# A change to a kernel

A Trainium2 kernel in raw Bass. Each change is traced through the code before it is run; then its result is given, and at the end why.

## The inputs

From the reference program:

~~~python
D_MODEL = 2048
BATCH = 1
SEQ = 256
DEPTH = 1
DEC_BATCH = 8
DEC_SEQ = 4
PAST_LEN = 2048
PAGE_SIZE = 128
RET_HEADS = 4
RET_DK = 256
RET_DV = 512
RET_CHUNK = 128
ROPE_BASE = 10000.0
RET_QK = RET_HEADS * RET_DK
RET_V = RET_HEADS * RET_DV
RWKV_HEADS = 16
RWKV_N = 64
RWKV_W = RWKV_HEADS * RWKV_N
DECAY_LORA = 64
AAA_LORA = 64
GATE_LORA = 160
SHIFT_W = 3 * RWKV_W + DECAY_LORA + AAA_LORA + GATE_LORA
D_FF = 5632
NORM_EPS = 1e-6
GN_EPS_RET = 1e-6
GN_EPS_RWKV = 64e-5
PROJ_W = 2 * RET_QK + 2 * RET_V + SHIFT_W + 2 * D_MODEL
Z_SPLITS = (RET_QK, 2 * RET_QK, 2 * RET_QK + RET_V, 2 * RET_QK + 2 * RET_V,
            2 * RET_QK + 2 * RET_V + SHIFT_W, 2 * RET_QK + 2 * RET_V + SHIFT_W + D_MODEL)
S_SPLITS = (RWKV_W, 2 * RWKV_W, 3 * RWKV_W, 3 * RWKV_W + DECAY_LORA, 3 * RWKV_W + DECAY_LORA + AAA_LORA)
kernel_name = "retention_rwkv7_gated_macaron_step"
_drawn_inputs = setup_inputs
def setup_inputs(seed: int = 0) -> dict:
    key = jax.random.key(seed)
    ks = jax.random.split(key, 32)
    f32 = jnp.float32
    L = DEPTH
    D = D_MODEL
    def nrm(k, shape, s):
        return jax.random.normal(k, shape, f32) * s
    return {
        "x_prompt": nrm(ks[0], (BATCH, SEQ, D), 1.0),
        "x_sample": nrm(ks[1], (DEC_BATCH, DEC_SEQ, D), 1.0),
        "state_ret": nrm(ks[2], (L, DEC_BATCH, RET_HEADS, RET_DK, RET_DV), 0.3),
        "state_rwkv": nrm(ks[3], (L, DEC_BATCH, RWKV_HEADS, RWKV_N, RWKV_N), 0.3),
        "state_shift": nrm(ks[4], (L, DEC_BATCH, SHIFT_W), 1.0),
        "norm_ffn1": 1.0 + nrm(ks[5], (L, D), 0.05),
        "ffn1_w_gu": nrm(ks[6], (L, D, 2 * D_FF), D ** -0.5),
        "ffn1_w_down": nrm(ks[7], (L, D_FF, D), D_FF ** -0.5),
        "norm_mix": 1.0 + nrm(ks[8], (L, D), 0.05),
        "w_in": nrm(ks[9], (L, D, PROJ_W), D ** -0.5),
        "w_ret_o": nrm(ks[10], (L, RET_V, D), RET_V ** -0.5),
        "rwkv_mu": jax.random.uniform(ks[11], (L, SHIFT_W), f32),
        "rwkv_w0": jax.random.uniform(ks[12], (L, RWKV_W), f32, -4.0, 0.0),
        "rwkv_w_up": nrm(ks[13], (L, DECAY_LORA, RWKV_W), 0.5 * DECAY_LORA ** -0.5),
        "rwkv_a0": nrm(ks[14], (L, RWKV_W), 0.5),
        "rwkv_a_up": nrm(ks[15], (L, AAA_LORA, RWKV_W), AAA_LORA ** -0.5),
        "rwkv_g_up": nrm(ks[16], (L, GATE_LORA, RWKV_W), GATE_LORA ** -0.5),
        "rwkv_k_k": 0.85 + nrm(ks[17], (L, RWKV_W), 0.05),
        "rwkv_k_a": 1.0 + nrm(ks[18], (L, RWKV_W), 0.05),
        "rwkv_r_k": nrm(ks[19], (L, RWKV_HEADS, RWKV_N), 0.1),
        "rwkv_ln_w": 1.0 + nrm(ks[20], (L, RWKV_W), 0.05),
        "rwkv_ln_b": nrm(ks[21], (L, RWKV_W), 0.01),
        "w_rwkv_o": nrm(ks[22], (L, RWKV_W, D), RWKV_W ** -0.5),
        "w_out": nrm(ks[23], (L, D, D), D ** -0.5),
        "norm_ffn2": 1.0 + nrm(ks[24], (L, D), 0.05),
        "ffn2_w_gu": nrm(ks[25], (L, D, 2 * D_FF), D ** -0.5),
        "ffn2_w_down": nrm(ks[26], (L, D_FF, D), D_FF ** -0.5),
        "norm_final": 1.0 + nrm(ks[27], (D,), 0.05),
    }
def setup_inputs(seed=0):
    import zlib
    import numpy as np
    out = dict(_drawn_inputs(seed))
    spreads = {}
    factors = {'rwkv_ln_w': 4.606, 'rwkv_ln_b': 25.687, 'norm_ffn2': 3.068}
    for name, (base, spread) in spreads.items():
        noise = np.random.default_rng([zlib.crc32(name.encode()), seed]).standard_normal(out[name].shape)
        drawn = base * np.exp(spread * noise) if base else spread * noise
        out[name] = __import__('jax').numpy.asarray(drawn.astype(out[name].dtype))
    for name, factor in factors.items():
        out[name] = (out[name] * factor).astype(out[name].dtype)
    return out
~~~

## The kernel

This version passes the check below. Parts that the changes do not touch are left out, as marked.

~~~python
from contextlib import ExitStack
import numpy as np
import concourse.bass as bass
from concourse import mybir
F32, F32R = mybir.dt.float32, mybir.dt.float32r
ALU, ACT = mybir.AluOpType, mybir.ActivationFunctionType
P = 128
D = 2048
KT = D // P
FF = 5632
HALF = FF // 2
HT = HALF // P
SEQ, SB, ST = 256, 8, 4
NS = SB * ST
T = SEQ + NS
RH, DK, DV = 4, 256, 512
VT = DV // P
RW = 1024
PAIRS = RW // P
# ... lines 20 to 26 left out
PP = 3 * P + 8
C_W0, C_A0, C_KK, C_KA, C_RK, C_LNW, C_LNB, C_OKA = (3 * P + n for n in range(8))
# ... lines 29 to 31 left out
C_KD = C_QD + SB * NS
C_FOLD = C_KD + 4
LEVELS = (2, 4, 8, 16, 32)
# ... lines 35 to 37 left out
IDLE = 10
MIX_BLOCKS, MIX_PAIRS = 18, 10
GATE_PAIRS = 2 * D // (2 * P)
# ... lines 41 to 54 stand in the diff
    "gh", "upd0", "u_s", "u1", "upd1", "u2", "upd2", "u_s_turned", "u3", "upd3", "upd_s", "out", "out_s", "mean", "var")
RW_ACT = tuple(f"{n}0" for n in EACH_ACT) + ("eye",) + tuple(f"{n}1" for n in EACH_ACT) + ("nv_out",) + tuple(f"y_out{s}" for s in LEVELS) + (
    "h_out", "us_out", "y_out", "y_high", "y_square", "y_root")
RW_DVE = tuple(f"{n}{q}" for q in range(2) for n in EACH_DVE) + ("x1", "xt1") + tuple(
# ... lines 59 to 67 stand in the diff
def each(q):
    return tuple((f"rw_{n}{q}", w) for n, w in EACH_GAPS) + (("rw_" + RW_GAPS[q][0], RW_GAPS[q][1]),)
GAPS = tuple(("ret_" + n, w) for n, w in RET_GAPS) + each(0) + each(1) + tuple(("rw_" + n, w) for n, w in RW_GAPS[2:])
# ... lines 71 to 77 left out
def last_block(j):
    return 2 * j + 1 if j < 8 else 8 + j
def build(nc, d):
    with ExitStack() as ctx:
# ... lines 82 to 90 left out
        psum = ctx.enter_context(nc.psum_tensor("psum", [P, 8, 512], F32))
# ... lines 92 to 110 left out
        scale = sb("scale", [P, T])
# ... lines 112 to 121 left out
        zs = sb("zs", [P, 3, 2, 1 + SEQ + SB * (ST + 1)])
# ... lines 123 to 168 left out
        ksq_hi = sb("ksq_hi", [P, T], F32R, at=place[0])
        bc = sb("bc", [P, T])
        ksq_lo = sb("ksq_lo", [P, T], F32R, at=place[0])
        kc = sb("kc", [P, T])
        ksq = kc
# ... lines 174 to 198 left out
        scores = sb("scores", [P, 384 + NS])
# ... lines 200 to 222 left out
        pp2 = sb("pp", [P, 2, PP])
        s0_2 = sb("s0", [P, 2, SB, N])
        rkv2 = sb("rkv", [P, 2, 3, T])
        rkv = rkv2[:, 0]
# ... lines 227 to 245 left out
        used = sem("used")
        psum_free = [sem("psum_free0"), sem("psum_free1")]
        loaded, mix_loaded = sem("loaded"), sem("mix_loaded")
        spilled, x_back = sem("spilled"), sem("x_back")
# ... lines 250 to 269 left out
        ret_pe, ret_act, ret_dve = sem("ret_pe"), sem("ret_act"), sem("ret_dve")
        rw_pe, rw_act, rw_dve, rw_pool = sem("rw_pe"), sem("rw_act"), sem("rw_dve"), sem("rw_pool")
# ... lines 272 to 274 left out
        zs_used = sem("zs_used")
# ... lines 276 to 286 left out
        def at(steps, name, unit):
            return unit * len(steps) + (steps.index(name) + 1)
# ... lines 289 to 301 left out
            def do(self, ins, wait=True):
                ins.then_inc(self.s, 1)
                self.n += 1
                if wait:
                    self.eng.wait_ge(self.s, self.base + self.n)
# ... lines 307 to 323 left out
        for n in range(2):
            if n:
                lora_ph = phase(2, 2, 1)
                mix_ph = phase(MIX_BLOCKS, MIX_PAIRS, RH)
                gates_ph = phase(GATE_BLOCKS, GATE_PAIRS, 1)
                ret_o_ph = phase(4, 2, PAIRS // 2)
                rw_o_ph = phase(2, 2, PAIRS // 2)
                w_out_ph = phase(4, 2, 4)
# ... lines 332 to 338 left out
        def units_free_of_rwkv(eng, i):
            eng.wait_ge(rw_dve, i * len(RW_DVE) + len(RW_DVE))
# ... lines 341 to 357 left out
        def mixed_in(eng, i, pairs=MIX_PAIRS):
            for s in range(2):
                eng.wait_ge(psum_free[s], i * 5 + (mix_ph[1] // 2 + (pairs + 1 - s) // 2))
        block = ctx.enter_context(nc.Block())
        @block.sync
        def _(sp):
# ... lines 364 to 390 left out
            def store_gate(j):
                sp.wait_ge(gate_z_made, j + 1)
                sp.dma_start(d["gates"][j // PAIRS, j % PAIRS // 2, j % 2], gate_z[:, j % 2, :, :]).then_inc(gate_z_sent[j % 2], 16)
# ... lines 394 to 403 left out
            def load_gate(i, j, n):
                wait(sp, gate_used, i * 2 + (n * PAIRS + j - 1))
                sp.dma_start(gate_m[:, j, :, :], d["gates"][n, i, j]).then_inc(gate_back[j], 16)
# ... lines 407 to 425 left out
        def _(pe):
# ... lines 427 to 430 left out
            def pair(i, ph, j, g, nblk, nk, hi, lo, widths=(P, P), ready=None, halves=False, between=None, unit=8):
# ... lines 432 to 435 left out
                for jj in range(j, j + nblk):
# ... lines 437 to 453 left out
                    mm.then_inc(used, 1)
# ... lines 455 to 512 left out
            def piece(i, ph, n, q, hi=h_hi, lo=h_lo):
# ... lines 514 to 526 left out
                if q == PARTS - 1:
                    mm.then_inc(used, 1)
            def transpose(out, in_, n=P):
                return pe.transpose(out, in_, ident[0:n, 0:n])
            def retention(h, weave):
                def step(mm):
                    mm.then_inc(ret_pe, 1)
                def after(s, steps, name):
                    pe.wait_ge(s, at(steps, name, h))
# ... lines 536 to 539 left out
                wait(pe, rw_act, h * len(RW_ACT))
# ... lines 541 to 585 left out
                after(ret_act, RET_ACT, "o_s0")
                for m in range(VT):
                    out = psum[:, 4 + m // 2, (m % 2) * SEQ:(m % 2 + 1) * SEQ]
                    pe.matmul(out, v_tok[:, 0, m * P:(m + 1) * P], scores[:, 0:SEQ], start=(m % 2 == 0), stop=False,
                              skip_group_check=True)
                    mm = pe.matmul(out[:, P:SEQ], v_tok[:, 1, m * P:(m + 1) * P], scores[:, SEQ:384], start=False,
# ... lines 592 to 600 left out
                after(ret_act, RET_ACT, "state0")
                pe.sem_inc(parted, 1)
                pe.matmul(psum[0:NS, 6, :], scores[0:NS, 384:384 + NS], v_tok_s[:, :], start=True, stop=False,
                          skip_group_check=True)
                cross(1, 6)
                after(ret_act, RET_ACT, "state1")
# ... lines 607 to 611 left out
                after(ret_act, RET_ACT, "o_s1")
# ... lines 613 to 627 left out
            def rwkv(i, weave):
                def step(mm):
                    mm.then_inc(rw_pe, 1)
                def after(s, steps, name):
                    pe.wait_ge(s, at(steps, name, i))
                def mixed(q):
                    if q:
                        after(rw_dve, RW_DVE, "masked_s0")
                    after(rw_dve, RW_DVE, f"up_low{q}")
                    triple = ((up_hi, lora_hi), (up_hi, lora_lo), (up_lo, lora_hi))
                    for n, (up, low) in enumerate(triple):
                        for v, bank in ((halves[0], 4), (halves[1], 5)):
                            pe.matmul(psum[:, bank, 0:T], up[v, 0, :], low[v, 0, :], start=(n == 0), stop=(n == 2))
                    for n, (up, low) in enumerate(triple):
# ... lines 642 to 647 stand in the diff
                    weave(f"rw_kk_sum{q}")
                    weave(f"rw_kk_root{q}")
                    after(rw_dve, RW_DVE, f"rk_low{q}")
# ... lines 651 to 654 left out
                    src = [ar[:, q, 0], bc[:, :], kc[:, :], rkv2[:, q, 2]]
                    for n in (3, 2, 0, 1):
                        if n == 0:
                            after(rw_dve, RW_DVE, f"abk{q}")
# ... lines 659 to 667 left out
                    after(rw_act, RW_ACT, f"turned_s{q}")
                    after(rw_dve, RW_DVE, f"bonus{q}")
# ... lines 670 to 684 left out
                    after(rw_act, RW_ACT, f"turned_out{q}")
# ... lines 686 to 715 left out
                after(rw_act, RW_ACT, "eye")
                before = "x1", "xt1"
                for s in LEVELS:
                    after(rw_pool, RW_POOL, f"lm{s}")
                    after(rw_dve, RW_DVE, before[0])
                    if s == 2:
                        after(rw_act, RW_ACT, "nv_out")
# ... lines 723 to 894 left out
        def _(act):
            ch = Chain(act, act_chain)
            def split(n, first, cols=BLK):
                slot = first % 2
                act.wait_ge(raw_landed[slot], n * 8 + 16 * (first // 2 + 1))
                wait(act, used, n + (first - 1))
                act.activation(w_hi[:, slot, 0:cols], raw[:, slot, 0:cols], ACT.Copy).then_inc(hi_made, 2)
            def split_parts(n, first):
                slot = first % 2
                act.wait_ge(raw_landed[slot], n * 8 + 16 * (first // 2 + 1))
                wait(act, used, n + (first - 1))
# ... lines 906 to 910 left out
            def root(r):
                act.wait_ge(mean_made, r + 1)
                act.activation(scale[:, :], psum[:, 4, 0:T], ACT.Sqrt, bias=eps_c[:, 0:1]).then_inc(root_made, 1)
            def gain(r, k):
                hi = (h_hi, xg_hi, h_hi, x)[r]
                act.activation(hi[:, k, :], x[:, k, :], ACT.Copy, scale=gains[:, r, k:k + 1]).then_inc(gained, 1)
# ... lines 917 to 927 left out
            def first_square(pairs):
                for k in pairs:
                    act.activation(first_sq[:, 2 * k:2 * k + 2, :], x[:, 2 * k:2 * k + 2, :], ACT.Square).then_inc(first_squares, 1)
# ... lines 931 to 940 left out
            def feed(n):
                for f in range(2):
                    (b, g), (bd, _) = ffn[n][f]
                    done = (2 * n + f) * (HT // 2)
                    gates = done
# ... lines 946 to 948 left out
                    def up(i):
# ... lines 950 to 959 left out
                        if is_first(i) and f == 0:
                            if n == 0:
                                root_begins()
                            root(2 * n)
                            split(4, b)
                        act.wait_ge(gate_scaled, i + (gates + 1))
# ... lines 966 to 992 left out
            root(1)
            for k in range(KT):
                act.wait_ge(normed, k + 1)
# ... lines 996 to 1002 stand in the diff
                ch.do(act.activation(dst[0:w, 0:tiles, 1:1 + SEQ], psum[0:w, s:s + tiles, 0:SEQ], ACT.Copy), wait=False)
                sample = dst[0:w, 0:tiles, 1 + SEQ:].rearrange("p a (b t) -> p a b t", t=ST + 1)
                for a in range(tiles):
                    ins = act.activation(sample[:, a, :, 1:], psum[0:w, s + a, SEQ:T].rearrange("p (b t) -> p b t", t=ST),
                                         ACT.Copy)
                    if a < tiles - 1:
                        ch.do(ins, wait=False)
                ins.then_inc(psum_free[g % 2], 1)
            act.wait_ge(lora_shifted, 1)
            ch.do(act.activation(rkv[0:64, 0, :], rkv[0:64, 0, :], ACT.Tanh), wait=False)
            ch.do(act.activation(rkv[:, 1, :], rkv[:, 1, :], ACT.Sigmoid), wait=False)
            ch.do(act.activation(rkv[0:3 * GATE1, 2, :], rkv[0:3 * GATE1, 2, :], ACT.Sigmoid))
            ch.do(act.activation(lora_hi[:, :, :], rkv[:, 0:2, :], ACT.Copy), wait=False)
            act.activation(lora_3[:, :], rkv[0:3 * GATE1, 2, :], ACT.Copy).then_inc(lora_high, 1)
            act.wait_ge(mix_loaded, 16 * MIX_LOADS)
            act.activation(head_w[:, :], head_raw[:, :], ACT.Copy).then_inc(head_made, 1)
            def read_out(i, ph, j):
                if j in (3, 4) or ph is mix_ph and j < 3:
                    return
                b, g = ph
                act.wait_ge(used, i * MIX_BLOCKS + (b + last_block(j) + 1))
# ... lines 1024 to 1026 left out
                if j < 3:
                    return z_copy(zs[:, j], 2, g + j)
                elif j < 7:
                    ins = act.activation(vg[:, 0, 2 * (j - 5):2 * (j - 5) + 2, :], psum[:, s:s + 2, 0:T], ACT.Copy)
                elif j == 7:
# ... lines 1032 to 1035 left out
            def piece(i, ph, n, q):
                if q == 0:
                    split_parts(i * MIX_BLOCKS, ph[0] + n + 1)
                if q == PARTS - 1:
                    for j in range(MIX_PAIRS - 1):
                        if last_block(j) == n:
                            read_out(i, ph, j)
            def gates_piece(n, q):
# ... lines 1044 to 1046 left out
                if q == PARTS - 1 and n % 2 == 1:
                    j = n // 2
                    if j < 2:
                        act.wait_ge(zs_used, RH)
                    act.wait_ge(used, b + n + 1)
# ... lines 1052 to 1056 left out
            def retention(h, weave):
                def step(ins):
                    ins.then_inc(ret_act, 1)
                def after(s, steps, name):
                    act.wait_ge(s, at(steps, name, h))
                after(ret_pe, RET_PE, "turned")
                step(act.activation(v_tok[:, :, :], psum[:, 6:8, :], ACT.Copy))
                act.wait_ge(rc_landed, h * 16 + 16)
                for tt in range(2):
                    ins = act.activation(k_tok[:, tt, :], psum[:, 4, tt * 256:(tt + 1) * 256], ACT.Copy,
                                         scale=rc[:, C_KD + tt:C_KD + tt + 1])
                    step(ins) if tt else ch.do(ins, wait=False)
                ch.do(act.activation(v_3[:, :], psum[0:3 * NS, 5, :], ACT.Copy), wait=False)
                step(act.activation(v_tok_s[:, :], psum[0:NS, 5, :], ACT.Copy))
                read_out(h, mix_ph, MIX_PAIRS - 1)
                weave("ret_turned")
                after(ret_pe, RET_PE, "scores")
                ch.do(act.activation(k_s[:, :], psum[0:3 * NS, 4, 0:256], ACT.Copy, scale=rc[0:3 * NS, C_KD + 2:C_KD + 3]))
# ... lines 1075 to 1097 left out
                    send(bb)
                after(ret_dve, RET_DVE, "o_sample_back")
                after(ret_act, RET_ACT, "o_prompt_out")
# ... lines 1101 to 1111 stand in the diff
            def rwkv(i, weave, final=False):
                def step(ins):
                    ins.then_inc(rw_act, 1)
                def after(s, steps, name):
                    act.wait_ge(s, at(steps, name, i))
# ... lines 1117 to 1128 stand in the diff
                    ch.do(act.activation(decays[:, 0, :], csum[:, 0, :], ACT.Exp, scale=-KAPPA), wait=False)
                    ch.do(act.activation(decays[:, 1, :], csum[:, 0, :], ACT.Exp, scale=KAPPA), wait=False)
                    step(act.activation(decays[:, 2, :], csum[:, 1, :], ACT.Exp, scale=-KAPPA))
                    weave(f"rw_kk_sum{q}")
                    after(rw_dve, RW_DVE, f"kk_max{q}")
                    step(act.activation(kn[:, :], kn[:, :], ACT.Sqrt))
                    after(rw_dve, RW_DVE, f"rk{q}")
# ... lines 1136 to 1141 left out
                    after(rw_pe, RW_PE, f"turned{q}")
# ... lines 1143 to 1146 left out
                    if not q:
                        ch.do(act.activation(xm[:, :, :], eye[:, :].unsqueeze(1).broadcast_to([P, NB, CH]), ACT.Copy), wait=False)
                        step(act.activation(xt[:, 1:NB, :], eye[:, :].unsqueeze(1).broadcast_to([P, NB - 1, CH]), ACT.Copy))
                    if not q:
                        act.wait_ge(pp_landed[1], i * 32 + 32)
                        after(rw_dve, RW_DVE, "masked0")
                        step(act.activation(up_hi[:, :, :], pp2[:, 1, 0:3 * P].rearrange("p (a m) -> p a m", m=P), ACT.Copy))
# ... lines 1154 to 1157 left out
                ch.do(act.activation(nv[:, 1:NB, :].rearrange("p a b -> p (a b)"), psum[:, 4, :], ACT.Copy), wait=False)
# ... lines 1159 to 1172 left out
                ch.do(act.activation(hs[:, :, 1, :], ar[:, :, 1, SEQ:T], ACT.Copy), wait=False)
                after(rw_pe, RW_PE, "gh")
                ch.do(act.activation(hs[:, :, 0, :], psum[:, 6:8, 256:256 + NS], ACT.Copy), wait=False)
# ... lines 1176 to 1178 left out
                for q in range(2):
                    ins = act.activation(us[:, q, :, :].rearrange("p a (b t) -> p b a t", t=ST),
                                         psum[:, 7, 320 + 64 * q:384 + 64 * q].rearrange("p (b a t) -> p b a t", a=2, t=ST), ACT.Copy)
                    step(ins) if q else ch.do(ins, wait=False)
# ... lines 1183 to 1185 left out
                for h in range(2):
                    dst = ysb[:, :, 0:SEQ].rearrange("p q (a h t) -> p h q a t", a=2, h=2)[:, h]
                    ins = act.activation(dst, psum[:, 6 + h, 0:256].rearrange("p (q a t) -> p q a t", q=2, a=2), ACT.Copy)
                    step(ins) if h else ch.do(ins, wait=False)
                after(rw_dve, RW_DVE, "y")
                step(act.activation(y_hi[:, :, :], ysb[:, :, :], ACT.Copy))
                weave("rw_out")
                after(rw_dve, RW_DVE, "centred")
                ch.do(act.activation(ysq[:, :, :], yc[:, :, :], ACT.Square))
# ... lines 1195 to 1202 left out
            for n in range(5, MIX_BLOCKS):
                for q in range(PARTS):
                    piece(0, mix_ph, n, q)
            def with_projections(i):
                def mine(n, q):
                    if (n, q) == (last_block(0), PARTS - 1):
                        act.wait_ge(zs_used, i + 1)
# ... lines 1210 to 1249 left out
        def _(dve):
            ch = Chain(dve, dve_chain)
            do = ch.do
            def split_half(n, first, half):
                slot, c = first % 2, slice(half * BLK // 2, (half + 1) * BLK // 2)
                dve.wait_ge(hi_made, n * 2 + (2 * first + half + 1))
                dve.tensor_tensor(w_lo[:, slot, c], raw[:, slot, c], w_hi[:, slot, c].bitcast(F32), ALU.subtract).then_inc(lo_made, 1)
            def split(n, first, cols=BLK):
                slot = first % 2
                dve.wait_ge(hi_made, n * 2 + 2 * (first + 1))
                dve.tensor_tensor(w_lo[:, slot, 0:cols], raw[:, slot, 0:cols], w_hi[:, slot, 0:cols].bitcast(F32),
                                  ALU.subtract).then_inc(lo_made, 2)
# ... lines 1262 to 1264 left out
            def gain_low(r, k):
                hi, lo = ((h_hi, h_lo), (xg_hi, xg_lo), (h_hi, h_lo))[r]
                dve.wait_ge(gained, r * KT + k + 1)
                dve.scalar_tensor_tensor(out=lo[:, k, :], in0=x[:, k, :], scalar=gains[:, r, k:k + 1],
                                         in1=hi[:, k, :].bitcast(F32), op0=ALU.mult, op1=ALU.subtract).then_inc(gained_lo, 1)
# ... lines 1270 to 1288 left out
            def feed(n):
                for f in range(2):
                    (b, g), (bd, gd) = ffn[n][f]
                    done = (2 * n + f) * (HT // 2)
                    gates = done
                    def product(i):
                        dve.wait_ge(used, i * 4 + (b + 4))
                        wait(dve, hidden_lo, i + done)
                        s = 2 * ((g + 1) % 2)
                        dve.tensor_tensor(prod[:, :, :], psum[:, s:s + 2, 0:T], twice(scale), ALU.mult).then_inc(up_scaled, 1)
                        dve.wait_ge(up_scaled, i + (done + 1))
                        dve.sem_inc(psum_free[(g + 1) % 2], 1)
                        dve.wait_ge(gate_made, i + (gates + 1))
                        dve.tensor_tensor(prod[:, :, :], prod[:, :, :], gate[:, :, :], ALU.mult).then_inc(hidden, 1)
                    def scale_gate(i):
                        dve.wait_ge(used, i * 4 + (b + 2))
                        wait(dve, hidden, i + done)
                        s = 2 * (g % 2)
                        dve.tensor_tensor(gate[:, :, :], psum[:, s:s + 2, 0:T], twice(scale), ALU.mult).then_inc(gate_scaled, 1)
                        dve.wait_ge(gate_scaled, i + (gates + 1))
                        dve.sem_inc(psum_free[g % 2], 1)
                    def low(i):
                        dve.wait_ge(hidden_hi, i + (done + 1))
                        pr = bass.ds(i * 2, 2)
                        dve.tensor_tensor(g_lo[:, pr, :], prod[:, :, :], g_hi[:, pr, :].bitcast(F32),
                                          ALU.subtract).then_inc(hidden_lo, 1)
# ... lines 1315 to 1342 left out
                        add(4, 8, bd, gd, DOWN, 0.5, 2 * n + 1, None if n else lora_ph[0])
            def twice(v):
                return v[:, :].unsqueeze(1).broadcast_to([P, 2, T])
# ... lines 1346 to 1351 stand in the diff
                                                op0=ALU.mult, op1=ALU.add))
                    dve.sem_inc(psum_free[(g + j) % 2], 1)
                    if r is None:
# ... lines 1355 to 1382 left out
                if r is None:
                    ch.loop(times, body, 2)
# ... lines 1385 to 1399 left out
            def shift(out, tmp, z, mu):
                do(dve.tensor_tensor(tmp[:, 0:SEQ], z[:, 0:SEQ], z[:, 1:1 + SEQ], ALU.subtract), wait=False)
                zq = samples(z[:, 1 + SEQ:])
                tq, oq = (v[:, SEQ:T].rearrange("p (b t) -> p b t", t=ST) for v in (tmp, out))
                do(dve.tensor_tensor(tq, zq[:, :, 0:ST], zq[:, :, 1:], ALU.subtract))
# ... lines 1405 to 1407 left out
            def z_scaled(dst, tiles, g, w=P, bank=None):
                s = 2 * (g % 2) if bank is None else bank
                do(dve.tensor_tensor(dst[0:w, 0:tiles, 1:1 + SEQ], psum[0:w, s:s + tiles, 0:SEQ],
                                     scale[0:w, 0:SEQ].unsqueeze(1).broadcast_to([w, tiles, SEQ]), ALU.mult), wait=False)
                per_token = scale[0:w, SEQ:T].rearrange("p (b t) -> p b t", t=ST)
                for a in range(tiles):
                    do(dve.tensor_tensor(samples(dst[0:w, a, 1 + SEQ:])[:, :, 1:],
                                         psum[0:w, s + a, SEQ:T].rearrange("p (b t) -> p b t", t=ST), per_token, ALU.mult),
                       wait=(a == tiles - 1))
                if bank is None:
                    dve.sem_inc(psum_free[g % 2], 1)
            def lora_z(k):
                w = P if k < 2 else 3 * GATE1
                return w, zs[0:w, 1 + k // 2, k % 2, :]
            def shift_lora(k):
                w, z = lora_z(k)
                do(dve.tensor_copy(samples(z[:, 1 + SEQ:])[:, :, 0], lpk[0:w, k * SB:(k + 1) * SB]))
# ... lines 1425 to 1430 stand in the diff
            dve.wait_ge(lora_landed, 16)
            dve.tensor_tensor(lora_w[:, :, :], lora_w[:, :, :], gains[:, 1, :].unsqueeze(2).broadcast_to([P, KT, GATE1]),
                              ALU.mult).then_inc(lora_gained, 1)
            tile(0)
            for k in range(KT):
# ... lines 1436 to 1440 left out
                dve.tensor_tensor(h_lo[:, k, :], prod[:, k % 2, :], h_hi[:, k, :].bitcast(F32), ALU.subtract).then_inc(normed_lo, 1)
                if k in FIRST_MIX:
                    split(0, mix_ph[0] + FIRST_MIX.index(k))
                if k == 2:
                    do(dve.memset(zs[:, :, :, 0:1], 0.0), wait=False)
                    do(dve.memset(last[:, :, :], 0.0), wait=False)
                    dve.wait_ge(used, b + 2)
                    z_scaled(zs[:, 1], 2, g)
                elif k == 7:
                    dve.wait_ge(strips_made, 1)
# ... lines 1451 to 1464 stand in the diff
            dve.sem_inc(lora_shifted, 1)
            dve.sem_inc(last_made, 1)
            z_main(1)
            def low_lora():
                dve.wait_ge(lora_high, 1)
                do(dve.tensor_tensor(lora_lo[:, :, :], rkv[:, 0:2, :], lora_hi[:, :, :].bitcast(F32), ALU.subtract), wait=False)
                third = slice(2 * GATE1, 3 * GATE1)
                dve.tensor_tensor(lora_3[third, :], rkv[third, 2, :], lora_3[third, :].bitcast(F32), ALU.subtract).then_inc(lora_made, 1)
            def up_low(q, i):
                dve.wait_ge(rw_act, at(RW_ACT, f"up_high{q}", i))
                do(dve.tensor_tensor(up_lo[:, :, :], pp2[:, q, 0:2 * P].rearrange("p (a m) -> p a m", m=P),
                                     up_hi[:, 0:2, :].bitcast(F32), ALU.subtract), wait=False)
# ... lines 1477 to 1482 stand in the diff
                s = 2 * ((g + j) % 2)
                factor = 1.0 if j == 3 else DK ** -0.5
# ... lines 1485 to 1489 left out
                do(dve.tensor_tensor(qk[:, 2 * (j - 3), :], rot[:, 0, :], rot[:, 1, :], ALU.subtract))
# ... lines 1491 to 1494 left out
            def piece(i, ph, n, q):
                if q in LOW_AT:
                    split_half(i * MIX_BLOCKS, ph[0] + n + 1, LOW_AT.index(q))
                if q == PARTS - 1 and n in (last_block(3), last_block(4)):
                    rotate(i, ph, 3 if n == last_block(3) else 4)
                if q == PARTS - 1 and n == last_block(2) and ph is mix_ph:
                    z_main(2)
            def shift_pair(i, q, a):
                z = zs[:, a, q, :]
                do(dve.tensor_copy(samples(z[:, 1 + SEQ:])[:, :, 0], shp[:, q, a * SB:(a + 1) * SB]))
                shift(rkv2[:, q, a, :], rot[:, a % 2, :], z, shp[:, q, 3 * SB + a:3 * SB + a + 1])
# ... lines 1506 to 1508 left out
            def shifts_end(i):
                dve.wait_ge(last_sent, i * 16 + 16)
                for a in range(3):
                    for q in range(2):
                        z = zs[:, a, q, :]
                        do(dve.tensor_copy(last[:, 2 * a + q, 0:1], z[:, SEQ:SEQ + 1]), wait=False)
                        do(dve.tensor_copy(last[:, 2 * a + q, 1:], samples(z[:, 1 + SEQ:])[:, :, ST]), wait=(a + q == 3))
                dve.sem_inc(zs_used, 1)
                dve.sem_inc(last_made, 1)
            def retention(h, weave):
                def after(s, steps, name):
                    dve.wait_ge(s, at(steps, name, h))
                def step(ins):
                    ins.then_inc(ret_dve, 1)
# ... lines 1523 to 1528 left out
                after(ret_act, RET_ACT, "v_s_out")
                step(dve.tensor_tensor(v_3[NS:2 * NS, :], psum[NS:2 * NS, 5, :], v_3[NS:2 * NS, :].bitcast(F32), ALU.subtract))
                weave("ret_turned")
                after(ret_pe, RET_PE, "scores")
                do(dve.tensor_tensor(scores[:, 0:SEQ], psum[:, 6, 0:SEQ], rc[:, 0:SEQ], ALU.mult), wait=False)
                do(dve.tensor_tensor(scores[:, SEQ:384], psum[:, 7, 0:P], rc[:, 0:P], ALU.mult), wait=False)
                step(dve.tensor_tensor(scores[0:NS, 384:384 + NS], psum[0:NS, 7, P:P + NS], rc[0:NS, 384:384 + NS], ALU.mult))
                after(ret_act, RET_ACT, "k_s_out")
                rest = slice(2 * NS, 3 * NS)
                step(dve.tensor_tensor(k_3[rest, :], k_s[rest, :], k_3[rest, :].bitcast(F32), ALU.subtract))
# ... lines 1539 to 1562 left out
                step(dve.tensor_copy(o_T[:, :, SEQ:T], psum[:, 6, 0:VT * NS].rearrange("p (m t) -> p m t", m=VT)))
                weave("ret_o_turned")
                after(ret_act, RET_ACT, "squared")
# ... lines 1566 to 1571 stand in the diff
                after(ret_act, RET_ACT, "root")
                do(dve.reciprocal(r_scale[:, :], r_scale[:, :]))
                step(dve.tensor_tensor(o_ret[:, bass.ds(h * VT, VT), :], o_T[:, :, :],
# ... lines 1575 to 1577 left out
            def retention_low(n):
                for k in range(3 * n, min(3 * n + 3, RH * VT)):
                    dve.wait_ge(o_hi, k + 1)
                    dve.tensor_tensor(or_lo[:, k, :], o_ret[:, k, :], or_hi[:, k, :].bitcast(F32), ALU.subtract).then_inc(o_lo, 1)
            def rwkv(i, weave, final=False):
                def after(s, steps, name):
                    dve.wait_ge(s, at(steps, name, i))
                def step(ins):
                    ins.then_inc(rw_dve, 1)
                def mul(out, a, b, wait=True):
                    do(dve.tensor_tensor(out, a, b, ALU.mult), wait=wait)
                def mixed(q):
                    pp, rkv = pp2[:, q], rkv2[:, q]
                    def c(n):
# ... lines 1592 to 1599 stand in the diff
                    weave(f"rw_lora{q}")
                    after(rw_pe, RW_PE, f"kk_sum{q}")
                    after(rw_dve, RW_DVE, f"summed{q}")
# ... lines 1603 to 1606 left out
                    after(rw_act, RW_ACT, f"exps{q}")
# ... lines 1608 to 1611 left out
                    after(rw_act, RW_ACT, f"rk_high{q}")
                    step(dve.tensor_tensor(rk_lo[:, :], rk[:, :], rk_hi[:, :].bitcast(F32), ALU.subtract))
                    weave(f"rw_kk_root{q}")
                    after(rw_act, RW_ACT, f"root{q}")
                    do(dve.reciprocal(kn[:, :], kn[:, :]))
                    do(dve.scalar_tensor_tensor(out=kk[:, :], in0=k_, scalar=c(C_KK), in1=kn[:, :], op0=ALU.mult, op1=ALU.mult))
# ... lines 1618 to 1650 left out
                after(rw_act, RW_ACT, "eye")
# ... lines 1652 to 1659 left out
                for n, s in enumerate(LEVELS):
# ... lines 1661 to 1672 left out
                    after(rw_dve, RW_DVE, f"x{s}")
# ... lines 1674 to 1720 left out
                step(dve.tensor_tensor(yc[:, :, :], ysb[:, :, :], psum[:, 6:8, 0:T], ALU.subtract))
                after(rw_act, RW_ACT, "y_square")
                step(dve.tensor_tensor(y_lo[:, :, :], ysq[:, :, :], ysq_hi[:, :, :].bitcast(F32), ALU.subtract))
# ... lines 1724 to 1726 left out
                after(rw_act, RW_ACT, "y_root")
# ... lines 1728 to 1730 left out
                for q in range(2):
                    do(dve.scalar_tensor_tensor(out=yc[:, q, :], in0=yc[:, q, :], scalar=pp2[:, q, C_LNW:C_LNW + 1],
                                                in1=y_rms[:, q, :], op0=ALU.mult, op1=ALU.mult), wait=(q == 1))
                for q in range(2):
                    do(dve.scalar_tensor_tensor(out=yc[:, q, :], in0=yc[:, q, :], scalar=pp2[:, q, C_LNB:C_LNB + 1],
                                                in1=bonus[:, q, :], op0=ALU.add, op1=ALU.add), wait=(q == 1))
                step(dve.tensor_tensor(o_rw[:, bass.ds(i * 2, 2), :], yc[:, :, :], gz[:, :, :], ALU.mult))
                after(rw_dve, RW_DVE, "done")
# ... lines 1739 to 1743 left out
            for n in range(4, MIX_BLOCKS):
                if n == 8:
                    low_lora()
                for q in range(PARTS):
                    piece(0, mix_ph, n, q)
# ... lines 1749 to 1760 left out
            def product(i, j, n):
                b, g, per = (*ret_o_ph, 2) if n == 0 else (*rw_o_ph, 1)
                s = 2 * ((g + j) % 2)
                dve.wait_ge(used, i * (2 * per) + (b + (j + 1) * per))
# ... lines 1765 to 1776 left out
            def merged_rest(i, j):
                pr = bass.ds(i * 4 + 2 * j, 2)
                dve.wait_ge(merged_hi, i * 2 + (j + 1))
                dve.tensor_tensor(m_lo[:, pr, :], prod_m[:, :, :], m_hi[:, pr, :].bitcast(F32), ALU.subtract).then_inc(merged_lo, 1)
            def ret_o(i):
# ... lines 1782 to 1790 left out
                if is_first(i):
                    for k in range(PAIRS):
                        dve.wait_ge(o_hi, RH * VT + k + 1)
                        dve.tensor_tensor(ow_lo[:, k, :], o_rw[:, k, :], ow_hi[:, k, :].bitcast(F32), ALU.subtract).then_inc(o_lo, 1)
            loop(dve, PAIRS // 2, ret_o)
            split(0, rw_o_ph[0])
            product(PAIRS // 2 - 1, 1, 0)
            split(0, rw_o_ph[0] + 1)
            for n in range(PAIRS):
# ... lines 1800 to 1806 stand in the diff
            dve.wait_ge(gained, 4 * KT)
            for n in range(KT // 2):
                pr = slice(2 * n, 2 * n + 2)
                dve.tensor_tensor(x[:, pr, :], x[:, pr, :], twice(scale), ALU.mult).then_inc(normed, 1)
        @block.gpsimd
        def _(pool):
            for dst, src in ((mean_w, "mean_w"), (ident, "ident")):
                pool.dma_start(dst[:], d[src]).then_inc(loaded, 16)
            pool.wait_ge(used, lora_ph[0])
# ... lines 1816 to 1825 left out
            pool.wait_ge(used, mix_ph[0] + 6)
# ... lines 1827 to 1830 left out
            def bring_pair(i, q, p):
                move(pp2[:, q, :], d["pp"][p], pp_landed[q])
                move(s0_2[:, q, :, :], d["s0"][p], pp_landed[q])
            def bring_pairs(i):
                pool.wait_ge(rw_dve, at(RW_DVE, "done", i))
# ... lines 1836 to 1842 left out
            def mix_step(i, final=False):
                if i:
# ... lines 1845 to 1847 left out
                    pool.wait_ge(rw_dve, at(RW_DVE, "centred", i - 1))
# ... lines 1849 to 1854 left out
                for e in range(2):
                    pool.wait_ge(ret_act, at(RET_ACT, f"state{e}", i))
                    move(d["ret_p"][i, e], s_out[:, e, :], rp_sent)
                units_free_of_retention(pool, i)
                for n, s in enumerate((1,) + LEVELS):
                    if s == 1:
                        pool.wait_ge(rw_dve, at(RW_DVE, "masked_s1", i))
                    elif s == 2:
                        pool.wait_ge(rw_dve, at(RW_DVE, "x1", i))
# ... lines 1864 to 1874 left out
                pool.wait_ge(rw_dve, at(RW_DVE, "u_s", i))
# ... lines 1876 to 1881 left out
                pool.wait_ge(rw_dve, at(RW_DVE, "s4", i))
                for q in range(2):
                    move(d["rwkv_p"][i * 2 + q], st[:, 3, q, :], wp_sent[q])
                pool.wait_ge(rw_dve, at(RW_DVE, "s_s", i))
# ... lines 1886 to 1895 left out
            move(shp[:, :, :], d["shp"][1], shp_landed)
            for i in range(RH):
                mix_step(i, i == RH - 1)
# ... lines 1899 to 1905 stand in the diff
    i = np.arange(P)
    j, i = np.meshgrid(i, i, indexing="ij")
    jc, ic = j[:, :CH] % CH, i[:, :CH]
# ... lines 1909 to 1940 left out
def kernel(**inputs):
# ... lines 1942 to 2024 left out
    d["gates"] = nc.dram_tensor("gates", (2, PAIRS // 2, 2, P, 2, T), F32).ap()
# ... lines 2026 to 2039 left out
~~~

## The check

Each version is built for the chip and then run in the instruction-level simulator with its race detector on. The run must end, and the outputs must be finite and agree with the reference within bounds. A version can fail by a data race, a semaphore race, a deadlock, NaN or inf, wrong values, a read of memory that it has not written, or a refusal by the build. The simulator fills memory that was never written with NaN and refuses most reads of bytes that still belong to an earlier tile. The race detector takes semaphore waits and drains, with what follows from them, as order. Queue order serves between TensorE's matmuls and transposes, except in the row-tile case below; on another engine it does not order a compute instruction's write after an earlier compute instruction's read, whatever the distance. It also counts as data races, when nothing orders them, two engines on one PSUM bank and 32-partition quadrant, reads included; two matmuls from different row tiles of one tiling mode into one bank and quadrant; and two Pool instructions in which different Q7 cores both read or both write the same 16 partitions, the cores being counted from each operand's start partition. A wait on an engine's compute instruction covers its earlier compute instructions. Most reads of SBUF or PSUM bytes last written under another tensor's name are refused, padding included.

## Change 1, to the kernel above

~~~diff
--- before.py
+++ after.py
@@ -41,14 +41,14 @@
 GATE_BLOCKS = 2 * GATE_PAIRS
 PARTS = 16
 LOW_AT = (3, 10)
-FIRST_MIX = (2, 6, 10, 14)
+FIRST_MIX = (2, 5, 8, 11, 14)
 RET_PE = ("turned", "scores", "cross0") + tuple(
     f"kv_s{b}{e}" for b in range(4) for e in "eo") + ("o_prompt", "kv0", "kv1", "cross1") + tuple(
     f"kv_s{b}{e}" for b in range(4, SB) for e in "eo") + ("o_turned", "norm")
 RET_ACT = ("v_out", "k_out", "v_s_out", "k_s_out", "o_s0", "o_prompt_out", "state0", "state1", "o_s1", "squared", "root")
 RET_DVE = ("q_owned", "v_parts", "masked", "k_parts", "k_owned0", "k_owned1", "o_sample_back", "summed", "done")
 EACH_PE = ("lora", "kk_sum", "bonus", "turned", "prods", "prods_s")
-EACH_ACT = ("up_high", "gates", "square", "exps", "root", "rk_high", "turned_s", "turned_out")
+EACH_ACT = ("up_high", "square", "gates", "exps", "root", "rk_high", "turned_s", "turned_out")
 EACH_DVE = ("up_low", "square_low", "summed", "kk_max", "rk", "rk_low", "abk", "bonus", "masked", "masked_s")
 RW_PE = tuple(f"{n}{q}" for q in range(2) for n in EACH_PE) + ("x1", "nv") + tuple(
     f"{w}{s}" for s in LEVELS for w in ("y", "d")) + (
@@ -59,9 +59,9 @@
     f"{x}{s}" for s in LEVELS[:-1] for x in ("xm", "x")) + (f"x{LEVELS[-1]}",) + (
     "u0", "s1", "u1", "s2", "u2", "s3", "u_s", "u3", "s4", "s_add", "s_s", "y", "y_low", "centred", "y_square_low", "done")
 RW_POOL = ("lm1", "lm2", "lm4", "v_own") + tuple(f"lm{s}" for s in LEVELS[2:]) + ("u_own",)
-RET_GAPS = (("turned", 2.6), ("scores", 4.2), ("kv_s0", 1.1), ("kv_s1", 1.1), ("kv_s2", 1.1), ("kv_s3", 1.4), ("kv1", 5.6),
+RET_GAPS = (("turned", 2.6), ("scores", 4.2), ("kv_s0", 1.1), ("kv_s1", 1.1), ("kv_s2", 1.1), ("kv_s3", 1.4), ("kv1", 6.2),
             ("kv_s4", 1.1), ("kv_s5", 1.1), ("kv_s6", 1.1), ("o_turned", 2.2), ("summed", 1.4), ("norm", 0.6))
-EACH_GAPS = (("lora", 3.1), ("kk_sum", 3.6), ("kk_root", 3.9), ("kk_exps", 1.6), ("kk_bonus", 1.6), ("turned", 1.7))
+EACH_GAPS = (("lora", 2.8), ("kk_sum", 3.6), ("kk_root", 3.9), ("kk_exps", 1.6), ("kk_bonus", 1.5), ("turned", 1.7))
 RW_GAPS = (("prods_s0", 2.1), ("prods_s1", 4), ("x1", 2.2), ("y2", 0.9), ("d2", 0.9), ("y4", 0.9), ("d4", 0.9), ("y8", 0.9),
            ("d8", 0.9), ("y16", 0.9), ("d16", 0.9), ("y32", 0.9), ("d32", 0.6), ("gh", 1.2), ("upd0", 0.5), ("u1", 0.6), ("upd1", 0.8),
            ("u2", 0.6), ("upd2", 0.8), ("u3", 0.6), ("upd3", 0.6), ("upd_s", 1.2), ("out", 1.8), ("mean", 2.9), ("var", 1))
@@ -642,6 +642,8 @@
                         pe.matmul(psum[:, 6, 0:T], up[:, 1, :], low[:, 1, :], start=(n == 0), stop=False)
                     step(pe.matmul(psum[:, 6, 0:T], up_hi[0:3 * GATE1, 2, :], lora_3[:, :], start=False, stop=True))
                     weave(f"rw_lora{q}")
+                    if q == 0:
+                        pe.wait_ge(ret_act, at(RET_ACT, "root", i))
                     after(rw_dve, RW_DVE, f"square_low{q}")
                     pe.matmul(psum[:, 7, 0:T], head_w[:, :], ksq_hi[:, :], start=True, stop=False)
                     step(pe.matmul(psum[:, 7, 0:T], head_w[:, :], ksq_lo[:, :], start=False, stop=True))
@@ -996,7 +998,6 @@
                 act.activation(h_hi[:, k, :], prod[:, k % 2, :], ACT.Copy).then_inc(normed_hi, 1)
                 if k in FIRST_MIX:
                     split(0, mix_ph[0] + FIRST_MIX.index(k))
-            split(0, mix_ph[0] + 4)
             split(0, mix_ph[0] + 5)
             def z_copy(dst, tiles, g, w=P):
                 s = 2 * (g % 2)
@@ -1101,11 +1102,16 @@
                 step(act.activation(o_sq[:, :, :], o_T[:, :, :], ACT.Square))
                 act.wait_ge(pp_landed[0], h * 32 + 32)
                 act.activation(up_hi[:, :, :], pp2[:, 0, 0:3 * P].rearrange("p (a m) -> p a m", m=P), ACT.Copy).then_inc(rw_act, 1)
+                act.wait_ge(zs_used, h + 1)
+                square(0)
                 weave("ret_o_turned")
                 weave("ret_summed")
                 after(ret_pe, RET_PE, "norm")
                 step(act.activation(r_scale[:, :], psum[:, 7, 0:T], ACT.Sqrt, bias=eps_c[:, 0:1], scale=float(D // DV)))
                 weave("ret_norm")
+            def square(q):
+                ch.do(act.activation(ksq[:, :], rkv2[:, q, 1, :], ACT.Square, scale=pp2[:, q, C_KK:C_KK + 1]))
+                act.activation(ksq_hi[:, :], ksq[:, :], ACT.Copy).then_inc(rw_act, 1)
             def retention_high(n):
                 for k in range(3 * n, min(3 * n + 3, RH * VT)):
                     act.activation(or_hi[:, k, :], o_ret[:, k, :], ACT.Copy).then_inc(o_hi, 1)
@@ -1117,12 +1123,12 @@
                 def mixed(q):
                     pp, rkv = pp2[:, q], rkv2[:, q]
                     c = lambda n: pp[:, n:n + 1]
+                    if q:
+                        after(rw_dve, RW_DVE, "masked_s0")
+                        square(1)
                     after(rw_pe, RW_PE, f"lora{q}")
                     ch.do(act.activation(wa[:, 0, :], psum[:, 4, 0:T], ACT.Sigmoid, bias=c(C_W0)), wait=False)
                     step(act.activation(wa[:, 1, :], psum[:, 5, 0:T], ACT.Sigmoid, bias=c(C_A0)))
-                    act.wait_ge(zs_used, i + 1)
-                    ch.do(act.activation(ksq[:, :], rkv[:, 1, :], ACT.Square, scale=c(C_KK)))
-                    step(act.activation(ksq_hi[:, :], ksq[:, :], ACT.Copy))
                     weave(f"rw_lora{q}")
                     after(rw_dve, RW_DVE, f"summed{q}")
                     ch.do(act.activation(gz[:, q, :], psum[:, 6, 0:T], ACT.Copy), wait=False)
@@ -1346,6 +1352,8 @@
             def add(times, per, b, g, cols, factor, r=None, following=None):
                 def take(i, j):
                     dve.wait_ge(used, i * per + (b + (j + 1) * per // 2))
+                    if r == 2:
+                        dve.wait_ge(x_back, i * 32 + 16 * (j + 1))
                     s = 2 * ((g + j) % 2)
                     pr = bass.ds(i * 4 + 2 * j, 2)
                     do(dve.scalar_tensor_tensor(out=x[:, pr, :], in0=psum[:, s:s + 2, 0:T], scalar=factor, in1=x[:, pr, :],
@@ -1425,6 +1433,9 @@
                 shift(rkv[0:w, k, :], rot[0:w, k % 2, :], z, lpk[0:w, 3 * SB + k:3 * SB + k + 1])
                 do(dve.tensor_copy(last[0:w, k, 0:1], z[:, SEQ:SEQ + 1]), wait=False)
                 do(dve.tensor_copy(last[0:w, k, 1:], samples(z[:, 1 + SEQ:])[:, :, ST]))
+            def z_main(j):
+                dve.wait_ge(used, mix_ph[0] + last_block(j) + 1)
+                z_scaled(zs[:, j], 2, mix_ph[1] + j)
             def tile(k):
                 dve.scalar_tensor_tensor(out=prod[:, k % 2, :], in0=x[:, k, :], scalar=gains[:, 1, k:k + 1], in1=scale[:, :],
                                          op0=ALU.mult, op1=ALU.mult).then_inc(normed, 1)
@@ -1451,14 +1462,11 @@
                     do(dve.tensor_copy(rot[:, 0, :], psum[:, 2 * ((g + 1) % 2), 0:T]))
                     dve.sem_inc(psum_free[(g + 1) % 2], 1)
                     dve.sem_inc(strips_out, 1)
-            def z_main(j):
-                dve.wait_ge(used, mix_ph[0] + last_block(j) + 1)
-                z_scaled(zs[:, j], 2, mix_ph[1] + j)
-            z_main(0)
+                elif k == 13:
+                    z_main(0)
             dve.wait_ge(mix_loaded, 16 * MIX_LOADS)
             dve.wait_ge(strips_joined, 1)
             shift_lora(0)
-            split(0, mix_ph[0] + 4)
             shift_lora(1)
             z_scaled(zs[:, 2], 1, g + 1, 3 * GATE1, 5)
             shift_lora(2)
@@ -1477,6 +1485,9 @@
                 mid = slice(GATE1, 2 * GATE1)
                 dve.tensor_tensor(up_hi[mid, 2, :], pp2[mid, q, 2 * P:3 * P], up_hi[mid, 2, :].bitcast(F32),
                                   ALU.subtract).then_inc(rw_dve, 1)
+            def square_low(q, i):
+                dve.wait_ge(rw_act, at(RW_ACT, f"square{q}", i))
+                dve.tensor_tensor(ksq_lo[:, :], ksq[:, :], ksq_hi[:, :].bitcast(F32), ALU.subtract).then_inc(rw_dve, 1)
             def rotate(i, ph, j):
                 b, g = ph
                 dve.wait_ge(used, i * MIX_BLOCKS + (b + last_block(j) + 1))
@@ -1566,6 +1577,7 @@
                 do(dve.tensor_tensor(o_sq[:, 0:2, :], o_sq[:, 0:2, :], o_sq[:, 2:4, :], ALU.add))
                 step(dve.tensor_tensor(o_sq[:, 0, :], o_sq[:, 0, :], o_sq[:, 1, :], ALU.add))
                 up_low(0, h)
+                square_low(0, h)
                 weave("ret_summed")
                 mixed_in(dve, h)
                 do(dve.tensor_tensor(o_T[:, :, :], o_T[:, :, :], vg[:, 1, :, :], ALU.mult), wait=False)
@@ -1592,8 +1604,8 @@
                         return pp[:, n:n + 1]
                     r_, k_, v_ = (rkv[:, n, :] for n in range(3))
                     do(dve.tensor_scalar(c(C_OKA), c(C_KA), -1.0, 1.0, ALU.mult, ALU.add), wait=False)
-                    after(rw_act, RW_ACT, f"square{q}")
-                    step(dve.tensor_tensor(ksq_lo[:, :], ksq[:, :], ksq_hi[:, :].bitcast(F32), ALU.subtract))
+                    if q:
+                        square_low(1, i)
                     after(rw_act, RW_ACT, f"gates{q}")
                     do(dve.tensor_tensor_scan(csum[:, 0, :], run_m[:, :], wa[:, 0, :], 0.0, ALU.mult, ALU.add))
                     step(dve.tensor_tensor(csum[:, 1, :], csum[:, 0, :], wa[:, 0, :], ALU.subtract))
@@ -1800,7 +1812,6 @@
                 product(n // 2, n % 2, 1)
                 split(0, rw_o_ph[0] + n + 2)
                 merged_rest(n // 2, n % 2)
-            dve.wait_ge(x_back, 16 * (KT // 2))
             add(4, 4, *w_out_ph, BLK, 1.0, 2, ffn[1][0][0][0])
             feed(1)
             inverse_root(3)
@@ -1899,7 +1910,9 @@
             mixing_over(pool)
             pool.wait_ge(spilled, 16)
             for k in range(KT // 2):
-                pool.wait_ge(used, rw_o_ph[0] + k)
+                pool.wait_ge(used, w_out_ph[0] + 2 * k - 2)
+                if k:
+                    pool.wait_ge(x_back, 16 * k)
                 pool.dma_start(x[:, 2 * k:2 * k + 2, :], d["spill"][:, 2 * k:2 * k + 2, :]).then_inc(x_back, 16)
 def consts():
     f = np.float32
~~~

### Trace

1. The hunks, in order.
 - `FIRST_MIX` gains a fifth entry. `EACH_ACT` puts `square` before `gates`. Gap widths `kv1`, `lora`, `kk_bonus` change.
 - PE `mixed`: new wait on `ret_act` "root" before the bank 7 matmuls of q=0.
 - ACT: `split(0, mix_ph[0] + 4)` after the tile loop goes.
 - ACT `retention`: new `zs_used` wait and `square(0)`, which writes `ksq` (`kc`) and `ksq_hi`. New helper `square`.
 - ACT `mixed`: the square leaves its place after lora; `square(1)` follows "masked_s0".
 - DVE `add`: an `x_back` wait per pair. `z_main` is defined earlier and `z_main(0)` moves to k=13; the +4 split goes from its old place.
 - DVE `square_low`: called in retention for q=0 and in `mixed` for q=1.
 - DVE: the single full `x_back` wait goes.
 - Pool: later `used` thresholds, and each reload waits for the previous one.

2. Split counts. FIRST_MIX index 0..4 at k=2,5,8,11,14 splits blocks +0..+4 on both ACT and DVE; ACT then does +5, and the DVE's `piece` at n=4 does `ph[0] + n + 1`, +5. `hi_made` is consumed in the same order. None is lost or doubled.

3. Can the splits hang inside the loop? ACT waits `used >= first-1`. At k=5 nothing of mix is needed; k=8 needs block +0 used; k=11 needs +1; k=14 needs +2. The question is whether a block needs h tiles not yet made. The old code at k=14 split +3, needing `used >= mix+2` before `h_hi` tile 15 existed, so blocks 0 and 1 cannot need the complete h. `z_scaled` multiplies these results by `scale` on the way out, and `gain(1)` and `gain_low(1)` make `xg_hi`, `xg_lo`: these blocks run on unscaled gained x. Block +2 is pair 1, also read through `z_main(1)`, so it belongs to the same class.

4. PSUM slots for those blocks. Pair 0 needs the slot of lora pair 0, freed at DVE k=2. Pair 1 needs that of lora pair 1, freed at k=7 by `dve.sem_inc(psum_free[(g + 1) % 2], 1)`. So block +2, split at k=8, can run before ACT reaches k=14. Pair 2 needs pair 0 freed, which `z_main(0)` at k=13 does. The DVE at k=13 waits `used >= mix+2`; blocks 0 and 1 were split at k=2 and k=5, both engines being past that point. No cycle appears. The PE lines for the strips are left out; by k=7 the same two splits precede `strips_made` as before.

5. Data of the early `z_main(0)`. It writes `zs[:, 0]` from column 1 on; the memset at k=2 wrote column 0, disjoint. Its last product is waited by `do`, then the slot is freed. `z_scaled` precedes it in the function and `scale` is already read by `tile`. This closes.

6. Step order on `rw_act`. Retention increments for `up_high0`, then `square(0)` increments for `square0`, then `mixed(0)` steps `gates0`. For q=1 comes `eye`, `up_high1`, then `square(1)` at the top of `mixed(1)`, then `gates1`. This equals the new tuple; its length is unchanged. `rw_dve` goes `up_low0`, `square_low0`, `summed0`, as EACH_DVE says; for q=1 `square_low(1, i)` stands where the old step stood.

7. Inputs of `square(0)`. `rkv2[:, 0, 1, :]` is written by `shift_pair`; `act.wait_ge(zs_used, h + 1)` covers it, since `shifts_end` increments at the end of the shifts. `pp2[:, 0]` is covered by `pp_landed[0] >= h*32+32`. Could the wait hang? ACT already waits for `zs_used, i + 1` at (block 1, part 15). The gaps sum to 85.0 over 288 parts, so part 32 is at 9.4, in `kv_s2`, ahead of this point. On the last unit the gates' pieces wait for `zs_used, RH` at n=1. No hang.

8. Storage of ksq. `ksq = kc`; `ksq_hi` is placed at `place[0]` just before `bc`, `ksq_lo` just before `kc`, which reads as overlays of them. `ksq_lo` is written under its own name and read by PE under it; `ksq` is read before that. For q=1, are `bc` and `kc` of q=0 still being read? PE transposes them before its prods; "masked_s0" follows prods_s0 by the step lists, and PE's own `mixed(1)` starts with that wait. ACT now holds it explicitly before `square(1)`. For q=0 of the next unit, retention comes after that unit's reads.

9. Could `bc` or `kc` share bytes with a retention buffer? `units_free_of_retention` hints at overlays, and the placements of `o_sq`, `o_T` and `r_scale` are left out. In the old code ACT could write ksq once PE lora0 was done, which needs only `up_low0` from the DVE, while the DVE still read `o_T` and `r_scale`; any wait in the callers is not printed. That speaks against sharing with those two. For `o_sq`, read by PE's norm after `square(0)`, the printed lines decide nothing.

10. Bank 7. ACT reads `psum[:, 7, 0:T]` for `root` in retention. Formerly `square_low0` implied root through ACT's order; now it does not. Would the kk_sum matmul overwrite that read? The added `pe.wait_ge(ret_act, at(RET_ACT, "root", i))` closes it. Root needs PE's norm, issued before `rwkv`, so no cycle.

11. Other implications lost with `square_low0`. It no longer says gates0 is done. PE's next wait is "rk_low0"; the DVE reaches that only after `gates0` and `exps0`. kk_sum writes only bank 7, while ACT's gate reads are banks 4 and 5. The DVE waits for `kk_sum0` before later work overwrites `kc`. This closes.

12. Gap widths. The total goes from 85.2 to 85.0. Part 64 (pair 1) falls at 18.9 and `kv_s4` ends at 18.8, so it is at the edge of `kv_s4` and `kv_s5`. Part 96 is at 28.3, past lora0's end at 28.0: `kk_sum0`, as before. Part 128 is at 37.8, in `kk_bonus0`; part 160 at 47.2, in `kk_sum1`; part 192 at 56.7, in `turned1`. The other events named keep their gaps; the exact rounding is in lines left out.

13. Reload of x. w_out starts at rw_o+8, by `phase(2, 2, PAIRS // 2)`. Pool k=0 now waits rw_o+6 against rw_o; k=7 waits w_out+12 against rw_o+7. Every reload is later, so no older reader is newly exposed. The DVE pair k=2i+j waits `i*32 + 16*(j+1)` = 16(k+1): 16 for i=0,j=0; 96 for i=2,j=1; 128 at the end. Two DMAs sharing one semaphore could fill each other's count, as the Trainium skill's DMA page says; `if k: pool.wait_ge(x_back, 16 * k)` keeps only one in flight, so each value is exact.

14. Does that cycle? Pool k needs used w_out+2k-2, blocks of pairs up to k-2. PE's pair k-2 needs the slot of pair k-4, taken after reload k-4. No cycle. Only r=2 takes this wait; the feeds pass r=2n+1.

15. Weighing. Nothing printed fails. The riskiest new access is `square(0)` in retention with the bank 7 reuse beside it; the latter is closed by the "root" wait, the inputs by `zs_used, h + 1`. The remaining doubt is an unseen overlay under `bc`/`kc`. A pass is the forecast.

Verdict before the run: it passes the check (chance of passing: 77 in 100).

### Result

The version passed the check. It also gave the right result on a Trainium2 chip.

## Why change 1 passed

A near version failed with a data race:

~~~text
PsumBankConflict: PSUM bank conflict (core 0): PE WRITE(psum) and the earlier Activation READ(psum) both use PSUM bank 7, partitions 0-31, and nothing orders them: the earlier instruction is Activation instruction #347 and engine PE is only synchronized with Activation instructions through #344.
Prior Instruction I-15592 : ACT Activation wait:S[ret_pe]>=25 out=[dt.float32@sb_r_scale_105_set:[[288, 128], [1, 288]]] in=[dt.float32@psum_set+3584:[[4096, 128], [1, 288]], dt.float32@sb_eps_c_58_set:[[2, 128], [1, 1]], 4, 0] func=ActivationFunctionType.Sqrt  update:S[ret_act]++1
[cut]
~~~

From that version to this one:

~~~diff
--- before.py
+++ after.py
@@ -643,4 +643,6 @@
                     step(pe.matmul(psum[:, 6, 0:T], up_hi[0:3 * GATE1, 2, :], lora_3[:, :], start=False, stop=True))
                     weave(f"rw_lora{q}")
+                    if q == 0:
+                        pe.wait_ge(ret_act, at(RET_ACT, "root", i))
                     after(rw_dve, RW_DVE, f"square_low{q}")
                     pe.matmul(psum[:, 7, 0:T], head_w[:, :], ksq_hi[:, :], start=True, stop=False)
~~~

The easiest place to break was PSUM bank 7. ACT's `root` step reads `psum[:, 7, 0:T]` into `r_scale`. PE's next use of that bank is the `kk_sum0` pair of matmuls. Before the change, `square0` was an ACT step inside `mixed(0)`, after the root, so PE's wait on `square_low0` covered the root as well. Now `square(0)` is issued in retention ahead of the root, and `square_low0` says nothing about it. The added `pe.wait_ge(ret_act, at(RET_ACT, "root", i))` restores the order. It closes no cycle on PE's side: the root's own wait is for PE's "norm", step 25 of `RET_PE`, issued earlier, and the passing run shows that the ACT work queued before the root does not hang either.

The near version lacks just that wait. Its message names the ACT Sqrt with `wait:S[ret_pe]>=25`, output `r_scale` and input `psum_set+3584`, which is 7 × 512, and says PE is synchronized with Activation only through #344, not #347. The later PE instruction is cut; it is likely the first `kk_sum0` matmul. The deciding rule is the check's: two engines on one bank and quadrant need an order. The Trainium skill's PSUM page calls the same overlap a hardware error.

The trace in hindsight. The forecast was right. Step 10 decided it: it found that `square_low0` no longer implies the root and named the added wait, which is exactly what the near version lacks. The sums of step 12 (85.2 and 85.0) and the reload counts of step 13 (16, 96, 128) recount correctly. Steps 8 and 9 rested on left-out lines, among them the placement of `o_sq`; step 12 left exact rounding open. The pass settles for the checker that no overlay there races or is misread, and that the schedule does not deadlock. The chip run shows a right result.

To carry over. When a producer step is moved ahead of another instruction on its engine, list every wait that had covered that instruction through engine order, and check that each later writer of the same PSUM bank still waits for its read.
